# A change to a kernel

A Trainium2 kernel in raw Bass. Each change is traced through the code before it is run; then its result is given, and at the end why.

## The inputs

From the reference program:

~~~python
D_MODEL = 2048
BATCH = 1
SEQ = 512
DEPTH = 1
DEC_BATCH = 8
DEC_SEQ = 4
PAST_LEN = 4096
PAGE_SIZE = 128
MIX_WIDTH = D_MODEL
GROUP_WIDTH = MIX_WIDTH // 4
HEAD_DIM = 128
N_HEADS_GRP = GROUP_WIDTH // HEAD_DIM
CHUNK_A = 128
POOL_WINDOWS = (2, 4, 8, 16)
POOL_STATE = max(POOL_WINDOWS) - 1
MLSTM_CHUNK = 64
CONV_W = 3
D_FF = ((8 * D_MODEL // 3) + 127) // 128 * 128
N_MEM = 256
MEM_HEADS = 4
MEM_HEAD_DIM = 128
MEM_WIDTH = MEM_HEADS * MEM_HEAD_DIM
N_IN = 10 * GROUP_WIDTH + 2 * N_HEADS_GRP
EPS = 1e-6
kernel_name = 'hybrid_headgroup_decoder_step'
~~~

The reference program's inputs, by name, type and shape:

~~~text
x_prompt: float32 [1, 512, 2048]
x_sample: float32 [8, 4, 2048]
mem_prompt: float32 [1, 256, 2048]
state_pool: float32 [1, 8, 15, 512]
state_conv: float32 [1, 8, 2, 512]
state_mlstm_c: float32 [1, 8, 4, 128, 128]
state_mlstm_n: float32 [1, 8, 4, 128]
state_mlstm_m: float32 [1, 8, 4]
state_ffn_conv: float32 [1, 8, 2, 11008]
cache_mem_k: float32 [1, 8, 256, 4, 128]
cache_mem_v: float32 [1, 8, 256, 4, 128]
norm_mix: float32 [1, 2048]
w_in: float32 [1, 2048, 5128]
w_s: float32 [1, 4, 128, 128]
b_s: float32 [1, 4, 128]
w_pool: float32 [1, 4, 128, 128]
pool_scale: float32 [1, 512]
b_gate: float32 [1, 8]
mlstm_norm: float32 [1, 512]
w_dconv: float32 [1, 3, 512]
w_out: float32 [1, 2048, 2048]
mem_norm: float32 [1, 2048]
w_kv: float32 [1, 2048, 1024]
norm_cross: float32 [1, 2048]
w_q: float32 [1, 2048, 512]
w_o: float32 [1, 512, 2048]
norm_ffn: float32 [1, 2048]
w_up: float32 [1, 2048, 11008]
w_fconv: float32 [1, 3, 11008]
w_down: float32 [1, 5504, 2048]
final_norm: float32 [2048]
~~~

## The kernel

This version passes the check below. Parts that the changes do not touch are left out, as marked.

~~~python
from contextlib import ExitStack
import numpy as np
import concourse.bass as bass
from concourse import mybir
F32 = mybir.dt.float32
F32R = mybir.dt.float32r
ALU = mybir.AluOpType
ACT = mybir.ActivationFunctionType
AX = mybir.AxisListType
P = 128
D = 2048
KD = D // P
SEQ = 512
NB, NT = 8, 4
NS = NB * NT
T = SEQ + NS
TH = T // 2
H = 4
GW = H * P
NM = 256
MT = NM // P
DFF = 5504
JF = DFF // P
CH = SEQ // P
PST = 15
EPS = 1e-6
SCALE = float(P) ** -0.5
UB = 8
RING = 4
GRP = 8
NG = JF // GRP
REST = JF - NG * GRP
U_MEM, O_MEM = 0, 0
U_GATE, O_GATE = U_MEM + 2 * 8, O_MEM + 8
U_PRE, O_PRE = U_GATE + 2, O_GATE + 1
U_MIX, O_MIX = U_PRE + 2 * 2 * H, O_PRE + 2 * H
PAN = 8
U_OUT, O_OUT = U_MIX + 2 * PAN * H, O_MIX + PAN * H
U_Q, O_Q = U_OUT + 2 * KD, O_OUT + KD
U_O, O_O = U_Q + 2 * H, O_Q + H
U_FFN, O_FFN = U_O + KD // 2, O_O + KD
FU, FO = 2 * 2 * GRP + KD, 2 * GRP + KD
U_LAST, O_LAST = U_FFN + NG * FU, O_FFN + NG * FO
U_LDN, O_LDN = U_LAST + 4 * REST, O_LAST + 2 * REST
N_UNITS = U_LDN + KD // 2
C_ID, C_ONE, C_TRI = 0, P, 2 * P
C_STRI = 3 * P
C_BLK = C_STRI + NS
C_PF = C_BLK + NB
C_PW = C_PF + 4 * H
C_INV = C_PW + H
C_EPS = C_INV + (PST + 1) * H
N_CST = C_EPS + 2
V_MEM, V_MIX, V_CROSS, V_FFN, V_FIN = [KD * n for n in range(5)]
V_BG = 5 * KD
V_PS = V_BG + 1
V_MN = V_PS + H
V_DC = V_MN + H
N_VEC = V_DC + 3 * H
EP = PST + SEQ
ES = PST + NT
PEXT = EP + NB * ES
CP = 2 + SEQ
CS = 2 + NT
CEXT = CP + NB * CS
CV = CEXT - 2
class Index:
    def __init__(self, const, reg=None, step=0):
        self.const, self.reg, self.step = const, reg, step
    def __add__(self, k):
        return Index(self.const + k, self.reg, self.step)
    def __sub__(self, k):
        return self + (-k)
    def value(self):
        return self.const if self.reg is None else self.reg * self.step + self.const
    def mod(self, m):
        assert self.step % m == 0
        return self.const % m
    def over(self, m):
        assert self.step % m == 0
        return Index(self.const // m, self.reg, self.step // m)
    def times(self, m):
        return Index(self.const * m, self.reg, self.step * m)
class Chain:
    def __init__(self, eng, sem):
        self.eng, self.sem, self.at = eng, sem, Index(0)
    def __call__(self, ins):
        ins.then_inc(self.sem, 1)
        self.at = self.at + 1
        self.eng.wait_ge(self.sem, self.at.value())
    def enter(self, reg, per, first=0):
        self.start, self.per = self.at.const, per
        self.at = Index(self.at.const - first * per, reg, per)
    def leave(self, times, first=0):
        used = self.at.const - (self.start - first * self.per)
        assert used == self.per, f"links in a round: {used}, not {self.per}"
        self.at = Index(self.start + times * self.per)
class Place:
    def __init__(self, at, spans):
        self.at, self.spans = at, [list(s) for s in spans]
    def take(self, name, shape, dt=F32):
        n = -(-int(np.prod(shape[1:])) * 4 // 32) * 32
        for s in self.spans:
            if s[1] - s[0] >= n:
                s[0] += n
                return self.at(name, s[0] - n, shape, dt)
        raise ValueError(f"no room for {name}")
def build(nc, ins, outs):
    ctx = ExitStack()
    with ctx:
        def sem(name):
            return ctx.enter_context(nc.semaphore(name))
        base = -(-nc.sbuf_base // 64) * 64
        def at(name, offset, shape, dt=F32):
            return nc.alloc_sbuf_tensor_at(name, shape, dt, offset=base + offset)
        ACT_B, UNIT_B = KD * T * 4, UB * P * 4
        R_X = 0
        R_AH = R_X + ACT_B
        R_AL = R_AH + ACT_B
        R_Y = R_AL + ACT_B
        R_RAW = R_Y + ACT_B
        R_WH = R_RAW + RING * UNIT_B
        R_WL = R_WH + RING * UNIT_B
        R_CST = R_WL + RING * UNIT_B
        R_VEC = R_CST + -(-N_CST * 4 // 32) * 32
        R_RSTD = R_VEC + -(-N_VEC * 4 // 32) * 32
        R_SQA = R_RSTD + T * 4
        R_MKV = R_SQA + T * 4
        R_FREE = R_MKV + 2 * H * NM * 4
        R_END = (nc.sbuf_usable_end - base) // 32 * 32
        R_SQT = R_END - 2 * T * 4
# ... lines 132 to 138 left out
        kc_t = at("kc_t", R_Y, [P, H, NB, NM])
        h_hi = at("h_hi", R_Y, [P, GRP, T], F32R)
        h_lo = at("h_lo", R_Y + GRP * T * 4, [P, GRP, T], F32R)
# ... lines 142 to 148 left out
        mk_t = at("mk_t", R_MKV, [P, H, NM])
        mv_t = at("mv_t", R_MKV + H * NM * 4, [P, MT, GW])
        sq_tmp = at("sq_tmp", R_SQT, [P, 2, T])
        vt_mem = at("vt_mem", R_FREE, [P, H, NM])
        rstd_m = rstd[:, 0:NM]
# ... lines 154 to 191 left out
        q_t = at("q_t", R_FREE, [P, H, T])
        assert R_FREE + H * T * 4 <= R_END
        vc_t = at("vc_t", R_AH, [P, NB, MT, GW])
        assert NB * MT * GW * 4 <= ACT_B
        o_hi = at("o_hi", R_AL, [P, H, T], F32R)
        o_lo = at("o_lo", R_AL + H * T * 4, [P, H, T], F32R)
        cross = Place(at, [(R_AL + 2 * H * T * 4, R_Y)])
        prob = cross.take("prob", [P, H, NM])
        prob_t = cross.take("prob_t", [P, H * MT, P])
        q_pad = cross.take("q_pad", [P, H, NB, NS])
        top = cross.take("top", [P, H])
        neg_top = cross.take("neg_top", [P, H])
        p_sum = cross.take("p_sum", [P, H])
        p_inv = cross.take("p_inv", [P, H])
        ffn = Place(at, [(R_MKV, R_END)])
        f_state = ffn.take("f_state", [P, 2 * JF, 2 * NB + 2])
        f_taps = ffn.take("f_taps", [P, 2 * JF, 3])
        ext = [ffn.take(f"ext{n}", [P, CEXT]) for n in range(2)]
        cv = [ffn.take(f"cv{n}", [P, CEXT]) for n in range(2)]
        ps_out = ctx.enter_context(nc.psum_tensor("ps_out", [P, 4, 512], F32))
        ps_a = ctx.enter_context(nc.psum_tensor("ps_a", [P, 2, 512], F32))
        ps_b = ctx.enter_context(nc.psum_tensor("ps_b", [P, 2, 512], F32))
        b4, b5, b6, b7 = ps_a[:, 0, :], ps_a[:, 1, :], ps_b[:, 0, :], ps_b[:, 1, :]
        landed = [sem(f"landed{n}") for n in range(RING)]
        hi_ready = sem("hi_ready")
        lo_ready = sem("lo_ready")
        half_used = sem("half_used")
        evacuated = sem("evacuated")
# ... lines 220 to 277 left out
        pad_zero = sem("pad_zero")
        pad_ready = sem("pad_ready")
        scored = sem("scored")
        topped = sem("topped")
        exped = sem("exped")
        normed = sem("normed")
        turned = sem("turned")
        turn_a = sem("turn_a")
        turn_v = sem("turn_v")
        attended = sem("attended")
        o_hi_done = sem("o_hi_done")
        o_lo_done = sem("o_lo_done")
# ... lines 290 to 297 left out
        dve_order = sem("dve_order")
        wall, x_d = ins["wall"], ins["x"]
        scratch = nc.dram_tensor("gate_rows", (H, 3, T), F32, kind="Internal").ap()
        K_MEM, K_MIX, K_Y, K_CROSS, K_FFN = [KD * n for n in range(5)]
        S_MEM, S_MIX, S_CROSS, S_FFN, S_FIN = range(5)
        def halves(ap):
            return ap.rearrange("p (a b) -> p a b", a=2)
        def out_view(o):
            q = o.mod(2)
            return ps_out[:, 2 * q:2 * q + 2, 0:TH]
        def out_bank(o, n):
            return ps_out[:, 2 * o.mod(2) + n, :]
        def smp(ap, before):
            return ap[:, before + SEQ:before + SEQ + NB * (before + NT)].rearrange("p (b t) -> p b t", t=before + NT)
        def by_smp(ap):
            return ap.rearrange("p (b t) -> p b t", t=NT)
        def eps(n=P):
            return cst[0:n, C_EPS:C_EPS + 1]
# ... lines 316 to 334 left out
        def _(pool):
            n_stored = [0]
            def store(dst, src):
                pool.dma_start(dst, src).then_inc(stored, 16)
                n_stored[0] += 16
            def squares(group, n):
                if group:
                    pool.wait_ge(ssq, group)
                for k in range(KD):
                    c = group * KD + k
                    pool.wait_ge(sq_done, c + 1)
                    if k == 0:
                        nc.gpsimd.tensor_copy(sq_sum[:, 0:n], sq_tmp[:, c % 2, 0:n]).then_inc(sq_added, 1)
                    else:
                        pool.wait_ge(sq_added, c)
                        nc.gpsimd.tensor_tensor(sq_sum[:, 0:n], sq_sum[:, 0:n], sq_tmp[:, c % 2, 0:n],
                                                ALU.add).then_inc(sq_added, 1)
# ... lines 352 to 409 left out
            pool.wait_ge(act_hi, K_CROSS)
            pool.dma_start(kc_t[:, :, :, :], ins["k_cache"]).then_inc(kc_in, 16)
            squares(S_CROSS, T)
            pool.wait_ge(half_used, 2 * U_O)
            nc.gpsimd.memset(q_pad[:, :, :, :], 0.0).then_inc(pad_zero, 1)
            pool.dma_start(vc_t[:, :, :, :], ins["v_cache"]).then_inc(vc_in, 16)
            pool.wait_ge(attended, CH + 1)
            pool.wait_ge(stored, 32)
            pool.dma_start(f_state[:, :, 0:2 * NB], ins["ffn_st"]).then_inc(fs_in, 16)
# ... lines 419 to 432 left out
        def _(act):
            def split_hi(n):
                s = n.mod(RING)
                act.wait_ge(landed[s], (n.over(RING) + 1).times(16).value())
                if n.reg is not None or n.const >= RING:
                    act.wait_ge(half_used, (n - (RING - 1)).times(2).value())
                nc.scalar.activation(w_hi[:, s, :], w_raw[:, s, :], ACT.Copy).then_inc(hi_ready, 1)
            def splits(u, n=2):
                for k in range(n):
                    if u.reg is not None or u.const + 2 + k < N_UNITS:
                        split_hi(u + 2 + k)
            def square(c, src, n=T):
                if c >= 2:
                    act.wait_ge(sq_added, c - 1)
                nc.scalar.activation(sq_tmp[:, c % 2, 0:n], src, ACT.Square).then_inc(sq_done, 1)
            def rms_root(group, dst, n=T):
                act.wait_ge(ssq, group + 1)
                nc.scalar.activation(halves(dst), ps_b[:, :, 0:n // 2], ACT.Sqrt, bias=eps(),
                                     scale=1.0 / D).then_inc(root, 1)
            def act_chunks(u, src, dst, gain=None):
                for k in range(KD):
                    scale = 1.0 if gain is None else vec[:, gain + k:gain + k + 1]
                    nc.scalar.activation(dst[:, k, :], src[:, k, :], ACT.Copy, scale=scale).then_inc(act_hi, 1)
                    if k % 8 == 7:
                        split_hi(Index(u + 2 + k // 8))
# ... lines 458 to 485 left out
            def o_or_u(j):
                act.wait_ge(evacuated, O_PRE + j + 1)
                if j < H:
                    nc.scalar.activation(y_t[:, 2 * H + j, :], y_t[:, 2 * H + j, :], ACT.Sigmoid).then_inc(o_gate, 1)
                else:
                    nc.scalar.activation(y_t[:, j - H, :], y_t[:, j - H, :], ACT.Gelu_apprx_tanh).then_inc(u_act, 1)
# ... lines 492 to 512 left out
            with act.Fori(0, H) as h:
                i = Index(0, h, 1)
                def slot(j):
                    splits(Index(U_MIX + 2 * j, h, 2 * PAN))
# ... lines 517 to 537 left out
                act.wait_ge(va_tr, (i + 1).value())
                nc.scalar.activation(va_tok[:, 0:CH, :].rearrange("p c d -> p (c d)"), b4, ACT.Copy).then_inc(va_copied, 1)
                nc.scalar.activation(va_tok[0:NS, CH, :], b5[0:NS, 0:P], ACT.Copy).then_inc(va_copied, 1)
                nc.scalar.activation(q_in[:, 0:SEQ], b7, ACT.Sqrt, bias=eps(), scale=1.0 / P).then_inc(h_root, 1)
                nc.scalar.activation(q_in[:, SEQ:T], b6[:, 0:NS], ACT.Sqrt, bias=eps(), scale=1.0 / P).then_inc(h_root, 1)
            act.wait_ge(half_used, 2 * U_OUT)
            act.wait_ge(d_done, H)
            act.wait_ge(c_done, H)
# ... lines 546 to 548 left out
            for m in range(KD):
                if m:
                    splits(Index(U_OUT + 2 * m))
                act.wait_ge(evacuated, O_OUT + m + 1)
                square(S_CROSS * KD + m, x_t[:, m, :])
            act_chunks(U_Q, x_t, a_hi, V_CROSS)
            for m in range(1, H):
                splits(Index(U_Q + 2 * m))
                if m == 1:
                    rms_root(S_CROSS, rstd[:, :])
            for i in range(CH + 1):
                r = P if i < CH else NS
                act.wait_ge(topped, i + 1)
                if i:
                    act.wait_ge(turned, i)
                for h in range(H):
                    nc.scalar.activation(prob[0:r, h, :], ps_a[0:r, h // 2, h % 2 * NM:(h % 2 + 1) * NM], ACT.Exp,
                                         bias=neg_top[0:r, h:h + 1], scale=SCALE,
                                         accum_out=p_sum[0:r, h:h + 1]).then_inc(exped, 1)
                act.wait_ge(turned, i + 1)
                nc.scalar.activation(prob_t[:, 0:4, 0:r], b6.rearrange("p (n t) -> p n t", n=4)[:, :, 0:r],
                                     ACT.Copy).then_inc(turn_a, 1)
                act.wait_ge(attended, i + 1)
                nc.scalar.activation(o_hi[:, :, P * i:P * i + r], b4.rearrange("p (n t) -> p n t", n=4)[:, :, 0:r],
                                     ACT.Copy).then_inc(o_hi_done, 1)
            for m in range(KD):
                if m % 2 == 0:
                    splits(Index(U_O + m // 2), 1)
                act.wait_ge(evacuated, O_O + m + 1)
                square(S_FFN * KD + m, x_t[:, m, :])
            act_chunks(U_FFN, x_t, a_hi, V_FFN)
            def hidden(u0, j, c, first):
                if not (first and j == 0):
                    splits(u0 + 4 * j)
                if first and j == 0:
                    rms_root(S_FFN, rstd[:, :])
                act.wait_ge(g_conv, (c + 1).value())
                nc.scalar.activation(cv[0][:, 0:CEXT - 2], cv[0][:, 0:CEXT - 2], ACT.Silu).then_inc(g_silu, 1)
                splits(u0 + 4 * j + 2)
                act.wait_ge(h_prod, (c + 1).value())
                nc.scalar.activation(h_hi[:, j, 0:SEQ], cv[0][:, 0:SEQ], ACT.Copy).then_inc(h_hi_done, 1)
                nc.scalar.activation(by_smp(h_hi[:, j, SEQ:T]), smp(cv[0], 2)[:, :, 0:NT], ACT.Copy).then_inc(h_hi_done, 1)
            def group(u0, c0, first=False):
                for j in range(GRP):
                    hidden(u0, j, c0 + j, first)
                for m in range(KD):
                    splits(u0 + 4 * GRP + m, 1)
# ... lines 596 to 600 left out
            for m in range(KD):
                if m % 2 == 0:
                    splits(Index(U_LDN + m // 2), 1)
                act.wait_ge(evacuated, O_LDN + m + 1)
                square(S_FIN * KD + m, x_t[:, m, :])
            rms_root(S_FIN, rstd[:, :])
        @block.tensor
        def _(pe):
            def ident(n=P):
                return cst[0:n, C_ID:C_ID + n]
            def ones(n=P, m=P):
                return cst[0:n, C_ONE:C_ONE + m]
            def blocks(o, u, pairs, hi, lo, n, wait_chunk=None, chunk_each=1):
                s = u.mod(RING)
                pe.wait_ge(hi_ready, (u + 1).value())
                pe.wait_ge(lo_ready, (u + 1).value())
                for b, c, first, last, ends in pairs:
                    if wait_chunk is not None:
                        wait_chunk(c)
                    wh, wl = w_hi[:, s, P * b:P * b + P], w_lo[:, s, P * b:P * b + P]
                    terms = [(wh, hi), (wh, lo), (wl, hi)]
                    for t, (w, a) in enumerate(terms):
                        for k, m in enumerate(range(0, n[0] * n[1], n[1])):
                            ins_ = nc.tensor.matmul(out_bank(o, k)[:, 0:n[1]], w, a[:, c, m:m + n[1]],
                                                    start=first and t == 0, stop=last and t == 2)
                    if ends:
                        ins_.then_inc(half_used, 1)
            def free(o):
                if o.reg is not None or o.const >= 2:
                    pe.wait_ge(evacuated, (o - 1).value())
            def output(o, u, hi, lo, n=(2, TH), wait_chunk=None):
                free(o)
                for v in range(2):
                    pairs = [(b, UB * v + b, v == 0 and b == 0, v == 1 and b == UB - 1, b % 4 == 3)
                             for b in range(UB)]
                    blocks(o, u + v, pairs, hi, lo, n, wait_chunk)
            def chunk_waits(k0):
                def wait(c):
                    pe.wait_ge(act_hi, k0 + c + 1)
                    pe.wait_ge(act_lo, k0 + c + 1)
                return wait
            def sum_squares(group, n=T):
                pe.wait_ge(sq_added, (group + 1) * KD)
                for k in range(2):
                    m = nc.tensor.matmul(ps_b[:, k, 0:n // 2], ones(), sq_sum[:, k * n // 2:(k + 1) * n // 2],
                                         start=True, stop=True)
                m.then_inc(ssq, 1)
            pe.wait_ge(cst_in, 32)
            for o in range(8):
                output(Index(O_MEM + o), Index(U_MEM + 2 * o), m_hi, m_lo, (1, NM),
                       chunk_waits(K_MEM) if o == 0 else None)
                if o == 0:
                    sum_squares(S_MEM, NM)
            output(Index(O_GATE), Index(U_GATE), a_hi, a_lo, wait_chunk=chunk_waits(K_MIX))
            pe.wait_ge(evacuated, O_MEM + 8)
            for h in range(H):
                for m in range(MT):
                    t = nc.tensor.transpose(ps_a[:, m, P * h:P * h + P], vt_mem[:, h, P * m:P * m + P], ident())
            t.then_inc(mv_tr, 1)
            pe.wait_ge(root, S_MEM + 1)
            sum_squares(S_MIX)
            def gates_by_token():
                pe.wait_ge(g_exps, 3)
                pe.wait_ge(mv_ready, MT)
                for q, row in enumerate((a_row, b_row)):
                    for c in range(CH + 1):
                        r = P if c < CH else NS
                        n = (q * (CH + 1) + c) * H
                        t = nc.tensor.transpose(b4[0:r, n:n + H], row[:, P * c:P * c + r], ident(H))
                t.then_inc(g_tr, 1)
            def head(h, i):
                def slot(j):
                    output(i.times(PAN) + (O_MIX + j), i.times(2 * PAN) + (U_MIX + 2 * j), a_hi, a_lo)
# ... lines 674 to 733 left out
                nc.tensor.matmul(b6[:, 0:TH], wp_t[:, :], y_t[:, H + h, 0:TH], start=True, stop=True)
                nc.tensor.matmul(b7[:, 0:TH], wp_t[:, :], y_t[:, H + h, TH:T], start=True, stop=True).then_inc(mixed, 1)
            for j in range(2 * H):
                output(Index(O_PRE + j), Index(U_PRE + 2 * j), a_hi, a_lo)
# ... lines 738 to 750 left out
            for m in range(1, H):
                output(Index(O_Q + m), Index(U_Q + 2 * m), a_hi, a_lo)
            pe.wait_ge(evacuated, O_Q + H)
            pe.wait_ge(root, S_CROSS + 1)
            for i in range(CH + 1):
                r = P if i < CH else NS
                if i:
                    pe.wait_ge(o_lo_done, i)
                if i < CH:
                    for h in range(H):
                        s_m = nc.tensor.matmul(ps_a[:, h // 2, h % 2 * NM:(h % 2 + 1) * NM], q_t[:, h, P * i:P * i + P],
                                               mk_t[:, h, :], start=True, stop=True)
                else:
                    pe.wait_ge(pad_ready, 1)
                    pe.wait_ge(kc_in, 16)
                    for h in range(H):
                        for b in range(NB):
                            s_m = nc.tensor.matmul(ps_a[0:NS, h // 2, h % 2 * NM:(h % 2 + 1) * NM], q_pad[:, h, b, :],
                                                   kc_t[:, h, b, :], start=b == 0, stop=b == NB - 1)
                s_m.then_inc(scored, 1)
                pe.wait_ge(normed, i + 1)
                if i:
                    pe.wait_ge(turn_v, i)
                for h in range(H):
                    for m in range(MT):
                        n = h * MT + m
                        s_m = nc.tensor.transpose(ps_b[:, n // 4, n % 4 * P:n % 4 * P + r], prob[0:r, h, P * m:P * m + P],
                                                  ident(r))
                s_m.then_inc(turned, 1)
                pe.wait_ge(turn_a, i + 1)
                pe.wait_ge(turn_v, i + 1)
                if i < CH:
                    for h in range(H):
                        for m in range(MT):
                            s_m = nc.tensor.matmul(b4[:, P * h:P * h + P], mv_t[:, m, P * h:P * h + P],
                                                   prob_t[:, h * MT + m, :], start=m == 0, stop=m == MT - 1)
                else:
                    pe.wait_ge(vc_in, 16)
                    for h in range(H):
                        for b in range(NB):
                            for m in range(MT):
                                s_m = nc.tensor.matmul(b4[:, P * h + NT * b:P * h + NT * b + NT],
                                                       vc_t[:, b, m, P * h:P * h + P],
                                                       prob_t[:, h * MT + m, NT * b:NT * b + NT],
                                                       start=m == 0, stop=m == MT - 1)
                s_m.then_inc(attended, 1)
            pe.wait_ge(o_hi_done, CH + 1)
            pe.wait_ge(o_lo_done, CH + 1)
            for m in range(KD):
                free(Index(O_O + m))
# ... lines 801 to 804 left out
            sum_squares(S_FFN)
            def hidden_waits(c0):
                def wait(c):
                    pe.wait_ge(h_hi_done, (c0 + c + 1).times(2).value())
                    pe.wait_ge(h_lo_done, (c0 + c + 1).times(2).value())
                return wait
            def group(u0, o0, c0, first=0):
                for j in range(first, 2 * GRP):
                    output(o0 + j, u0 + 2 * j, a_hi, a_lo)
                for m in range(KD):
                    free(o0 + 2 * GRP + m)
                    blocks(o0 + 2 * GRP + m, u0 + 4 * GRP + m, [(b, b, b == 0, b == GRP - 1, b % 4 == 3) for b in range(GRP)],
                           h_hi, h_lo, (2, TH), hidden_waits(c0) if m == 0 else None)
            group(Index(U_FFN), Index(O_FFN), Index(0), first=1)
            with pe.Fori(1, NG) as g:
                group(Index(U_FFN, g, FU), Index(O_FFN, g, FO), Index(0, g, GRP))
            for j in range(2 * REST):
                output(Index(O_LAST + j), Index(U_LAST + 2 * j), a_hi, a_lo)
            for m in range(KD):
                free(Index(O_LDN + m))
                a = REST * (m % 2)
                blocks(Index(O_LDN + m), Index(U_LDN + m // 2),
                       [(a + c, c, c == 0, c == REST - 1, c == REST - 1) for c in range(REST)], h_hi, h_lo, (2, TH),
                       hidden_waits(Index(NG * GRP)) if m == 0 else None)
            sum_squares(S_FIN)
        @block.vector
        def _(dve):
# ... lines 832 to 834 left out
            def splits(u, n=2):
                for k in range(2, n + 2):
                    if u.reg is None and u.const + k >= N_UNITS:
                        continue
                    s = (u + k).mod(RING)
                    dve.wait_ge(hi_ready, (u + k + 1).value())
                    tt(w_lo[:, s, :], w_raw[:, s, :], w_hi[:, s, :], ALU.subtract).then_inc(lo_ready, 1)
            def chunk_lo(count, dst, src, hi, gain=None):
                dve.wait_ge(act_hi, count + 1)
                if gain is None:
                    tt(dst, src, hi, ALU.subtract).then_inc(act_lo, 1)
                else:
                    stt(dst, src, vec[:, gain:gain + 1], hi, ALU.mult, ALU.subtract).then_inc(act_lo, 1)
            def act_chunks(u, k0, src, gain=None):
                for k in range(KD):
                    chunk_lo(k0 + k, a_lo[:, k, :], src[:, k, :], a_hi[:, k, :], None if gain is None else gain + k)
                    if k % 8 == 7:
                        splits(Index(u + k // 8), 1)
            def inv_root(group, r):
                dve.wait_ge(root, group + 1)
                nc.vector.reciprocal(r, r).then_inc(rstd_ready, 1)
                dve.wait_ge(rstd_ready, group + 1)
            def summed(u):
                dve.wait_ge(half_used, (u + 1).times(2).value())
            def evac(o, u, dst):
                summed(u)
                tt(halves(dst), out_view(o), halves(rstd[:, :]), ALU.mult).then_inc(evacuated, 1)
            def evac_ext(o, u, dst, before):
                summed(u)
                tt(dst[:, before:before + TH], out_bank(o, 0)[:, 0:TH], rstd[:, 0:TH], ALU.mult)
                tt(dst[:, before + TH:before + SEQ], out_bank(o, 1)[:, 0:SEQ - TH], rstd[:, TH:SEQ], ALU.mult)
                tt(smp(dst, before)[:, :, before:before + NT], by_smp(out_bank(o, 1)[:, SEQ - TH:TH]),
                   by_smp(rstd[:, SEQ:T]), ALU.mult).then_inc(evacuated, 1)
                dve.wait_ge(evacuated, (o + 1).value())
            def add_to_x(o, m):
                tt(halves(x_t[:, m, :]), out_view(o), halves(x_t[:, m, :]), ALU.add).then_inc(evacuated, 1)
            def conv3(dst, src, taps):
                n = CEXT - 2
                link(ts(dst[:, 0:n], src[:, 0:n], taps(0), None, ALU.mult))
                link(stt(dst[:, 0:n], src[:, 1:n + 1], taps(1), dst[:, 0:n], ALU.mult, ALU.add))
                return stt(dst[:, 0:n], src[:, 2:n + 2], taps(2), dst[:, 0:n], ALU.mult, ALU.add)
# ... lines 876 to 879 left out
                if k % 8 == 7:
                    splits(Index(k // 8), 1)
            dve.wait_ge(sq_done, KD)
            inv_root(S_MEM, rstd_m)
            done = 0
            for o in range(8):
                u = U_MEM + 2 * o
                if o:
                    splits(Index(u))
                    for k in range(done, min(done + 3, KD)):
                        chunk_lo(K_MIX + k, a_lo[:, k, :], x_t[:, k, :], a_hi[:, k, :], V_MIX + k)
                    done = min(done + 3, KD)
                summed(Index(u + 1))
                dst = mk_t[:, o, :] if o < H else vt_mem[:, o - H, :]
                tt(dst, out_bank(Index(o), 0)[:, 0:NM], rstd_m, ALU.mult).then_inc(evacuated, 1)
            def scan(bufs, pad, shifts, op):
                a, b = bufs
                for s in shifts:
                    n = a.shape[2]
                    link(tt(b[:, :, pad:n], a[:, :, pad:n], a[:, :, pad - s:n - s], op))
                    a, b = b, a
                return a[:, :, pad:n]
            def by_chunk(row):
                return row.rearrange("p (c t) -> p c t", t=P)
            SHIFTS_P, SHIFTS_S = [1 << n for n in range(7)], [1, 2]
            def gates_1():
                dve.wait_ge(mv_ready, MT)
                for b in scan_p:
                    nc.vector.memset(b[:, :, 0:P // 2], 0.0)
                for b in scan_s:
                    nc.vector.memset(b[:, :, 0:2], 0.0)
                dve.wait_ge(evacuated, O_GATE + 1)
                link(ts(gate[:, :], gate[:, :], vec[:, V_BG:V_BG + 1], None, ALU.add))
                link(copy(b_row[:, :], gate[32:32 + H, :]))
                stt(f_row[:, :], b_row[:, :], -1.0, b_row[:, :], ALU.mult, ALU.min).then_inc(f_ready, 1)
                dve.wait_ge(f_exp, 1)
                ts(m_row[:, :], m_row[:, :], 1.0, None, ALU.add).then_inc(f_exp1, 1)
            def gates_2():
                dve.wait_ge(f_log, 1)
                lp, ls = scan_p[0][:, :, P // 2:], scan_s[0][:, :, 2:]
                stt(lp, by_chunk(b_row[:, 0:SEQ]), 0.0, by_chunk(w_row[:, 0:SEQ]), ALU.min, ALU.subtract)
                link(stt(ls, by_smp(b_row[:, SEQ:T]), 0.0, by_smp(w_row[:, SEQ:T]), ALU.min, ALU.subtract))
                bp = scan(scan_p, P // 2, SHIFTS_P, ALU.add)
                bs = scan(scan_s, 2, SHIFTS_S, ALU.add)
                copy(by_chunk(b_row[:, 0:SEQ]), bp)
                link(copy(by_smp(b_row[:, SEQ:T]), bs))
                link(tt(a_row[:, :], gate[0:H, :], b_row[:, :], ALU.subtract))
# ... lines 927 to 943 left out
            def gates_4():
                m_p, m_s = by_chunk(m_row[:, 0:SEQ]), by_smp(m_row[:, SEQ:T])
                ts(r3[:, 0, :], m_row[:, :], -1.0, None, ALU.mult)
                tt(by_chunk(r3[:, 1, 0:SEQ]), m_p, m_prev[:, :].unsqueeze(2).broadcast_to([H, CH, P]), ALU.subtract)
                tt(by_smp(r3[:, 1, SEQ:T]), m_s, ms_in[:, :].unsqueeze(2).broadcast_to([H, NB, NT]), ALU.subtract)
                link(tt(w_row[:, :], b_row[:, :], m_row[:, :], ALU.add))
                tt(by_chunk(b_row[:, 0:SEQ]), by_chunk(a_row[:, 0:SEQ]), m_p[:, :, P - 1:P].broadcast_to([H, CH, P]),
                   ALU.subtract)
                tt(by_smp(b_row[:, SEQ:T]), by_smp(a_row[:, SEQ:T]), m_s[:, :, NT - 1:NT].broadcast_to([H, NB, NT]),
                   ALU.subtract).then_inc(g_rows, 1)
# ... lines 954 to 969 left out
                def o_(j):
                    return i.times(PAN) + (O_MIX + j)
                def u_(j):
                    return i.times(2 * PAN) + (U_MIX + 2 * j)
                def col(t, n):
                    return t[:, bass.ds(h + n, 1)]
# ... lines 976 to 1091 left out
            LINKS = 25
# ... lines 1093 to 1109 left out
                if m:
                    splits(Index(U_Q + 2 * m))
                evac(Index(O_Q + m), Index(U_Q + 2 * m + 1), q_t[:, m, :])
            dve.wait_ge(pad_zero, 1)
            dve.wait_ge(evacuated, O_Q + H)
            for b in range(NB):
                m = copy(q_pad[:, :, b, NT * b:NT * b + NT], q_t[:, :, SEQ + NT * b:SEQ + NT * b + NT])
            m.then_inc(pad_ready, 1)
            for i in range(CH + 1):
                r = P if i < CH else NS
                dve.wait_ge(scored, i + 1)
                link(nc.vector.tensor_reduce(top[0:r, :], ps_a[0:r, :, :].rearrange("p a (h m) -> p (a h) m", m=NM),
                                             AX.X, ALU.max))
                ts(neg_top[0:r, :], top[0:r, :], -SCALE, None, ALU.mult).then_inc(topped, 1)
                dve.wait_ge(exped, H * (i + 1))
                link(nc.vector.reciprocal(p_inv[0:r, :], p_sum[0:r, :]))
                tt(prob[0:r, :, :], prob[0:r, :, :], p_inv[0:r, :].unsqueeze(2).broadcast_to([r, H, NM]), ALU.mult)\
                    .then_inc(normed, 1)
                dve.wait_ge(turned, i + 1)
                copy(prob_t[:, 4:8, 0:r], b7.rearrange("p (n t) -> p n t", n=4)[:, :, 0:r]).then_inc(turn_v, 1)
                dve.wait_ge(o_hi_done, i + 1)
                tt(o_lo[:, :, P * i:P * i + r], b4.rearrange("p (n t) -> p n t", n=4)[:, :, 0:r],
                   o_hi[:, :, P * i:P * i + r], ALU.subtract).then_inc(o_lo_done, 1)
            for m in range(KD):
                if m % 2 == 0:
                    splits(Index(U_O + m // 2), 1)
                dve.wait_ge(half_used, 2 * U_O + m + 1)
                add_to_x(Index(O_O + m), m)
            act_chunks(U_FFN, K_FFN, x_t, V_FFN)
            inv_root(S_FFN, rstd[:, :])
            dve.wait_ge(fs_in, 32)
            for e in ext:
                link(nc.vector.memset(e[:, 0:2], 0.0))
            def hidden(u0, o0, j, c, first):
                for k in range(2):
                    n = (c.times(2) + k).value()
# ... lines 1146 to 1164 left out
            def group(u0, o0, c0, first=False):
                for j in range(GRP):
                    hidden(u0, o0, j, c0 + j, first)
                for m in range(KD):
                    splits(u0 + (4 * GRP + m), 1)
                    summed(u0 + (4 * GRP + m))
                    add_to_x(o0 + (2 * GRP + m), m)
# ... lines 1172 to 1188 left out
    def cols(w, a):
        return w[:, a:a + P]
    def panel(w):
        k = w.shape[0] // P
        return w.reshape(k // UB, UB, P, P).transpose(0, 2, 1, 3).reshape(k // UB, P, UB * P)
    w_in, w_up, w_down, w_o = i["w_in"][0], i["w_up"][0], i["w_down"][0], i["w_o"][0]
    out = np.zeros((N_UNITS, P, UB * P), np.float32)
    at = 0
    def put(units):
        nonlocal at
        out[at:at + units.shape[0], :, 0:units.shape[2]] = units
        at += units.shape[0]
# ... lines 1201 to 1218 left out
    for c0 in range(0, JF, GRP):
# ... lines 1220 to 1251 left out
def by_feature(v):
    v = v.reshape(v.shape[:-1] + (v.shape[-1] // P, P))
    return np.ascontiguousarray(np.moveaxis(np.moveaxis(v, -1, 0), -1, 1))
def vectors(i):
    v = np.zeros((P, N_VEC), np.float32)
    for at, name in ((V_MEM, "mem_norm"), (V_MIX, "norm_mix"), (V_CROSS, "norm_cross"), (V_FFN, "norm_ffn")):
        v[:, at:at + KD] = by_feature(i[name][0])
    v[:, V_FIN:V_FIN + KD] = by_feature(i["final_norm"])
    v[0:H, V_BG] = i["b_gate"][0, 0:H]
    v[32:32 + H, V_BG] = i["b_gate"][0, H:2 * H]
    v[:, V_PS:V_PS + H] = by_feature(i["pool_scale"][0])
    v[:, V_MN:V_MN + H] = by_feature(i["mlstm_norm"][0])
    v[:, V_DC:V_DC + 3 * H] = by_feature(i["w_dconv"][0]).reshape(P, 3 * H)
    return v
def laid_out(i):
# ... lines 1267 to 1279 left out
    return {
# ... lines 1281 to 1288 left out
        "b_s": np.concatenate([np.tile(b_s, (1, CH)), np.tile(b_s[:, 0:NT], (1, NB))], axis=1),
# ... lines 1290 to 1299 left out
OUTPUTS = {
# ... lines 1301 to 1305 left out
def kernel(**inputs):
# ... lines 1307 to 1311 left out
    for name, a in laid_out(i).items():
        arrays["in_" + name] = a = np.ascontiguousarray(a)
        ins[name] = nc.dram_tensor("in_" + name, a.shape, mybir.dt.from_np(a.dtype), kind="ExternalInput").ap()
    for name, shape in OUTPUTS.items():
        outs[name] = nc.dram_tensor("out_" + name, shape, F32, kind="ExternalOutput").ap()
# ... lines 1317 to 1335 left out
~~~

## The check

Each version is built for the chip and then run in the instruction-level simulator with its race detector on. The run must end, and the outputs must be finite and agree with the reference within bounds. A version can fail by a data race, a semaphore race, a deadlock, NaN or inf, wrong values, a read of memory that it has not written, or a refusal by the build. The simulator fills memory that was never written with NaN and refuses most reads of bytes that still belong to an earlier tile.

## Change 1, to the kernel above

~~~diff
--- before.py
+++ after.py
@@ -192,17 +192,17 @@
         q_t = at("q_t", R_FREE, [P, H, T])
         assert R_FREE + H * T * 4 <= R_END
         vc_t = at("vc_t", R_AH, [P, NB, MT, GW])
-        assert NB * MT * GW * 4 <= ACT_B
+        assert NB * MT * GW * 4 + 2 * NB * NS * 4 <= ACT_B and MT * GW == H * NM
         o_hi = at("o_hi", R_AL, [P, H, T], F32R)
         o_lo = at("o_lo", R_AL + H * T * 4, [P, H, T], F32R)
         cross = Place(at, [(R_AL + 2 * H * T * 4, R_Y)])
-        prob = cross.take("prob", [P, H, NM])
-        prob_t = cross.take("prob_t", [P, H * MT, P])
-        q_pad = cross.take("q_pad", [P, H, NB, NS])
-        top = cross.take("top", [P, H])
-        neg_top = cross.take("neg_top", [P, H])
-        p_sum = cross.take("p_sum", [P, H])
-        p_inv = cross.take("p_inv", [P, H])
+        prob = [cross.take(f"prob{n}", [P, H, NM]) for n in range(2)]
+        prob_t = [cross.take(f"prob_t{n}", [P, H * MT, P]) for n in range(2)]
+        top = [cross.take(f"top{n}", [P, H]) for n in range(2)]
+        neg_top = [cross.take(f"neg_top{n}", [P, H]) for n in range(2)]
+        p_sum = [cross.take(f"p_sum{n}", [P, H]) for n in range(2)]
+        p_inv = [cross.take(f"p_inv{n}", [P, H]) for n in range(2)]
+        q_pad = [at("q_pad0", R_AL - 2 * NB * NS * 4, [P, 2, NB, NS]), at("q_pad1", R_RAW - 2 * NB * NS * 4, [P, 2, NB, NS])]
         ffn = Place(at, [(R_MKV, R_END)])
         f_state = ffn.take("f_state", [P, 2 * JF, 2 * NB + 2])
         f_taps = ffn.take("f_taps", [P, 2 * JF, 3])
@@ -212,6 +212,8 @@
         ps_a = ctx.enter_context(nc.psum_tensor("ps_a", [P, 2, 512], F32))
         ps_b = ctx.enter_context(nc.psum_tensor("ps_b", [P, 2, 512], F32))
         b4, b5, b6, b7 = ps_a[:, 0, :], ps_a[:, 1, :], ps_b[:, 0, :], ps_b[:, 1, :]
+        ps_score = [ps_a, ps_out[:, 2:4, :]]
+        ps_value = [ps_out[:, n, :].rearrange("p (h t) -> p h t", h=H) for n in range(2)]
         landed = [sem(f"landed{n}") for n in range(RING)]
         hi_ready = sem("hi_ready")
         lo_ready = sem("lo_ready")
@@ -411,7 +413,8 @@
             pool.dma_start(kc_t[:, :, :, :], ins["k_cache"]).then_inc(kc_in, 16)
             squares(S_CROSS, T)
             pool.wait_ge(half_used, 2 * U_O)
-            nc.gpsimd.memset(q_pad[:, :, :, :], 0.0).then_inc(pad_zero, 1)
+            for pad in q_pad:
+                nc.gpsimd.memset(pad[:, :, :, :], 0.0).then_inc(pad_zero, 1)
             pool.dma_start(vc_t[:, :, :, :], ins["v_cache"]).then_inc(vc_in, 16)
             pool.wait_ge(attended, CH + 1)
             pool.wait_ge(stored, 32)
@@ -556,20 +559,28 @@
                 splits(Index(U_Q + 2 * m))
                 if m == 1:
                     rms_root(S_CROSS, rstd[:, :])
+            def exps(i):
+                r = P if i < CH else NS
+                act.wait_ge(topped, i + 1)
+                if i >= 2:
+                    act.wait_ge(turned, i - 1)
+                for h in range(H):
+                    nc.scalar.activation(prob[i % 2][0:r, h, :], ps_score[i % 2][0:r, h // 2, h % 2 * NM:(h % 2 + 1) * NM],
+                                         ACT.Exp, bias=neg_top[i % 2][0:r, h:h + 1], scale=SCALE,
+                                         accum_out=p_sum[i % 2][0:r, h:h + 1]).then_inc(exped, 1)
+            exps(0)
+            exps(1)
             for i in range(CH + 1):
                 r = P if i < CH else NS
-                act.wait_ge(topped, i + 1)
-                if i:
-                    act.wait_ge(turned, i)
-                for h in range(H):
-                    nc.scalar.activation(prob[0:r, h, :], ps_a[0:r, h // 2, h % 2 * NM:(h % 2 + 1) * NM], ACT.Exp,
-                                         bias=neg_top[0:r, h:h + 1], scale=SCALE,
-                                         accum_out=p_sum[0:r, h:h + 1]).then_inc(exped, 1)
                 act.wait_ge(turned, i + 1)
-                nc.scalar.activation(prob_t[:, 0:4, 0:r], b6.rearrange("p (n t) -> p n t", n=4)[:, :, 0:r],
+                if i >= 2:
+                    act.wait_ge(attended, i - 1)
+                nc.scalar.activation(prob_t[i % 2][:, 0:4, 0:r], b6.rearrange("p (n t) -> p n t", n=4)[:, :, 0:r],
                                      ACT.Copy).then_inc(turn_a, 1)
+                if i + 2 <= CH:
+                    exps(i + 2)
                 act.wait_ge(attended, i + 1)
-                nc.scalar.activation(o_hi[:, :, P * i:P * i + r], b4.rearrange("p (n t) -> p n t", n=4)[:, :, 0:r],
+                nc.scalar.activation(o_hi[:, :, P * i:P * i + r], ps_value[i % 2][:, :, 0:r],
                                      ACT.Copy).then_inc(o_hi_done, 1)
             for m in range(KD):
                 if m % 2 == 0:
@@ -610,7 +621,7 @@
                 return cst[0:n, C_ID:C_ID + n]
             def ones(n=P, m=P):
                 return cst[0:n, C_ONE:C_ONE + m]
-            def blocks(o, u, pairs, hi, lo, n, wait_chunk=None, chunk_each=1):
+            def blocks(o, u, pairs, hi, lo, n, wait_chunk=None, late=False):
                 s = u.mod(RING)
                 pe.wait_ge(hi_ready, (u + 1).value())
                 pe.wait_ge(lo_ready, (u + 1).value())
@@ -623,6 +634,8 @@
                         for k, m in enumerate(range(0, n[0] * n[1], n[1])):
                             ins_ = nc.tensor.matmul(out_bank(o, k)[:, 0:n[1]], w, a[:, c, m:m + n[1]],
                                                     start=first and t == 0, stop=last and t == 2)
+                        if late and t == 0:
+                            ins_.then_inc(half_used, 1)
                     if ends:
                         ins_.then_inc(half_used, 1)
             def free(o):
@@ -649,7 +662,7 @@
             for o in range(8):
                 output(Index(O_MEM + o), Index(U_MEM + 2 * o), m_hi, m_lo, (1, NM),
                        chunk_waits(K_MEM) if o == 0 else None)
-                if o == 0:
+                if o == 1:
                     sum_squares(S_MEM, NM)
             output(Index(O_GATE), Index(U_GATE), a_hi, a_lo, wait_chunk=chunk_waits(K_MIX))
             pe.wait_ge(evacuated, O_MEM + 8)
@@ -752,48 +765,54 @@
                 output(Index(O_Q + m), Index(U_Q + 2 * m), a_hi, a_lo)
             pe.wait_ge(evacuated, O_Q + H)
             pe.wait_ge(root, S_CROSS + 1)
-            for i in range(CH + 1):
-                r = P if i < CH else NS
-                if i:
-                    pe.wait_ge(o_lo_done, i)
+            def scores(i):
+                bank = ps_score[i % 2]
+                if i >= 2:
+                    pe.wait_ge(exped, H * (i - 1))
                 if i < CH:
                     for h in range(H):
-                        s_m = nc.tensor.matmul(ps_a[:, h // 2, h % 2 * NM:(h % 2 + 1) * NM], q_t[:, h, P * i:P * i + P],
-                                               mk_t[:, h, :], start=True, stop=True)
+                        m = nc.tensor.matmul(bank[:, h // 2, h % 2 * NM:(h % 2 + 1) * NM], q_t[:, h, P * i:P * i + P],
+                                             mk_t[:, h, :], start=True, stop=True)
                 else:
                     pe.wait_ge(pad_ready, 1)
                     pe.wait_ge(kc_in, 16)
                     for h in range(H):
                         for b in range(NB):
-                            s_m = nc.tensor.matmul(ps_a[0:NS, h // 2, h % 2 * NM:(h % 2 + 1) * NM], q_pad[:, h, b, :],
-                                                   kc_t[:, h, b, :], start=b == 0, stop=b == NB - 1)
-                s_m.then_inc(scored, 1)
+                            m = nc.tensor.matmul(bank[0:NS, h // 2, h % 2 * NM:(h % 2 + 1) * NM], q_pad[h // 2][:, h % 2, b, :],
+                                                 kc_t[:, h, b, :], start=b == 0, stop=b == NB - 1)
+                m.then_inc(scored, 1)
+            scores(0)
+            scores(1)
+            for i in range(CH + 1):
+                r = P if i < CH else NS
                 pe.wait_ge(normed, i + 1)
-                if i:
-                    pe.wait_ge(turn_v, i)
                 for h in range(H):
                     for m in range(MT):
                         n = h * MT + m
-                        s_m = nc.tensor.transpose(ps_b[:, n // 4, n % 4 * P:n % 4 * P + r], prob[0:r, h, P * m:P * m + P],
-                                                  ident(r))
-                s_m.then_inc(turned, 1)
+                        t = nc.tensor.transpose(ps_b[:, n // 4, n % 4 * P:n % 4 * P + r],
+                                                prob[i % 2][0:r, h, P * m:P * m + P], ident(r))
+                t.then_inc(turned, 1)
+                if i + 2 <= CH:
+                    scores(i + 2)
                 pe.wait_ge(turn_a, i + 1)
                 pe.wait_ge(turn_v, i + 1)
+                if i >= 2:
+                    pe.wait_ge(o_lo_done, i - 1)
+                value = ps_value[i % 2]
                 if i < CH:
                     for h in range(H):
                         for m in range(MT):
-                            s_m = nc.tensor.matmul(b4[:, P * h:P * h + P], mv_t[:, m, P * h:P * h + P],
-                                                   prob_t[:, h * MT + m, :], start=m == 0, stop=m == MT - 1)
+                            v = nc.tensor.matmul(value[:, h, :], mv_t[:, m, P * h:P * h + P],
+                                                 prob_t[i % 2][:, h * MT + m, :], start=m == 0, stop=m == MT - 1)
                 else:
                     pe.wait_ge(vc_in, 16)
                     for h in range(H):
                         for b in range(NB):
                             for m in range(MT):
-                                s_m = nc.tensor.matmul(b4[:, P * h + NT * b:P * h + NT * b + NT],
-                                                       vc_t[:, b, m, P * h:P * h + P],
-                                                       prob_t[:, h * MT + m, NT * b:NT * b + NT],
-                                                       start=m == 0, stop=m == MT - 1)
-                s_m.then_inc(attended, 1)
+                                v = nc.tensor.matmul(value[:, h, NT * b:NT * b + NT], vc_t[:, b, m, P * h:P * h + P],
+                                                     prob_t[i % 2][:, h * MT + m, NT * b:NT * b + NT],
+                                                     start=m == 0, stop=m == MT - 1)
+                v.then_inc(attended, 1)
             pe.wait_ge(o_hi_done, CH + 1)
             pe.wait_ge(o_lo_done, CH + 1)
             for m in range(KD):
@@ -808,13 +827,22 @@
                     pe.wait_ge(h_hi_done, (c0 + c + 1).times(2).value())
                     pe.wait_ge(h_lo_done, (c0 + c + 1).times(2).value())
                 return wait
+            def down2(o, u, wait):
+                for m in range(2):
+                    free(o + m)
+                    blocks(o + m, u + m, [(b, b, b == 0, False, m == 0 and b == 3) for b in range(GRP - 1)],
+                           h_hi, h_lo, (2, TH), wait if m == 0 else None)
+                for m in range(2):
+                    blocks(o + m, u + m, [(GRP - 1, GRP - 1, False, True, True)], h_hi, h_lo, (2, TH),
+                           wait if m == 0 else None, late=m == 1)
             def group(u0, o0, c0, first=0):
                 for j in range(first, 2 * GRP):
                     output(o0 + j, u0 + 2 * j, a_hi, a_lo)
-                for m in range(KD):
+                down2(o0 + 2 * GRP, u0 + 4 * GRP, hidden_waits(c0))
+                for m in range(2, KD):
                     free(o0 + 2 * GRP + m)
                     blocks(o0 + 2 * GRP + m, u0 + 4 * GRP + m, [(b, b, b == 0, b == GRP - 1, b % 4 == 3) for b in range(GRP)],
-                           h_hi, h_lo, (2, TH), hidden_waits(c0) if m == 0 else None)
+                           h_hi, h_lo, (2, TH))
             group(Index(U_FFN), Index(O_FFN), Index(0), first=1)
             with pe.Fori(1, NG) as g:
                 group(Index(U_FFN, g, FU), Index(O_FFN, g, FO), Index(0, g, GRP))
@@ -880,7 +908,10 @@
                 if k % 8 == 7:
                     splits(Index(k // 8), 1)
             dve.wait_ge(sq_done, KD)
-            inv_root(S_MEM, rstd_m)
+            def mem_out(o):
+                summed(Index(U_MEM + 2 * o + 1))
+                dst = mk_t[:, o, :] if o < H else vt_mem[:, o - H, :]
+                tt(dst, out_bank(Index(o), 0)[:, 0:NM], rstd_m, ALU.mult).then_inc(evacuated, 1)
             done = 0
             for o in range(8):
                 u = U_MEM + 2 * o
@@ -889,9 +920,11 @@
                     for k in range(done, min(done + 3, KD)):
                         chunk_lo(K_MIX + k, a_lo[:, k, :], x_t[:, k, :], a_hi[:, k, :], V_MIX + k)
                     done = min(done + 3, KD)
-                summed(Index(u + 1))
-                dst = mk_t[:, o, :] if o < H else vt_mem[:, o - H, :]
-                tt(dst, out_bank(Index(o), 0)[:, 0:NM], rstd_m, ALU.mult).then_inc(evacuated, 1)
+                if o == 1:
+                    inv_root(S_MEM, rstd_m)
+                    mem_out(0)
+                if o:
+                    mem_out(o)
             def scan(bufs, pad, shifts, op):
                 a, b = bufs
                 for s in shifts:
@@ -1110,26 +1143,40 @@
                 if m:
                     splits(Index(U_Q + 2 * m))
                 evac(Index(O_Q + m), Index(U_Q + 2 * m + 1), q_t[:, m, :])
-            dve.wait_ge(pad_zero, 1)
+            def tops(i):
+                r = P if i < CH else NS
+                dve.wait_ge(scored, i + 1)
+                link(nc.vector.tensor_reduce(top[i % 2][0:r, :], ps_score[i % 2][0:r, :, :].rearrange("p a (h m) -> p (a h) m", m=NM),
+                                             AX.X, ALU.max))
+                ts(neg_top[i % 2][0:r, :], top[i % 2][0:r, :], -SCALE, None, ALU.mult).then_inc(topped, 1)
+            def over_sum(i):
+                r = P if i < CH else NS
+                dve.wait_ge(exped, H * (i + 1))
+                link(nc.vector.reciprocal(p_inv[i % 2][0:r, :], p_sum[i % 2][0:r, :]))
+                tt(prob[i % 2][0:r, :, :], prob[i % 2][0:r, :, :], p_inv[i % 2][0:r, :].unsqueeze(2).broadcast_to([r, H, NM]),
+                   ALU.mult).then_inc(normed, 1)
             dve.wait_ge(evacuated, O_Q + H)
+            tops(0)
+            tops(1)
+            over_sum(0)
+            dve.wait_ge(pad_zero, 2)
             for b in range(NB):
-                m = copy(q_pad[:, :, b, NT * b:NT * b + NT], q_t[:, :, SEQ + NT * b:SEQ + NT * b + NT])
+                for k in range(2):
+                    m = copy(q_pad[k][:, :, b, NT * b:NT * b + NT], q_t[:, 2 * k:2 * k + 2, SEQ + NT * b:SEQ + NT * b + NT])
             m.then_inc(pad_ready, 1)
             for i in range(CH + 1):
                 r = P if i < CH else NS
-                dve.wait_ge(scored, i + 1)
-                link(nc.vector.tensor_reduce(top[0:r, :], ps_a[0:r, :, :].rearrange("p a (h m) -> p (a h) m", m=NM),
-                                             AX.X, ALU.max))
-                ts(neg_top[0:r, :], top[0:r, :], -SCALE, None, ALU.mult).then_inc(topped, 1)
-                dve.wait_ge(exped, H * (i + 1))
-                link(nc.vector.reciprocal(p_inv[0:r, :], p_sum[0:r, :]))
-                tt(prob[0:r, :, :], prob[0:r, :, :], p_inv[0:r, :].unsqueeze(2).broadcast_to([r, H, NM]), ALU.mult)\
-                    .then_inc(normed, 1)
                 dve.wait_ge(turned, i + 1)
-                copy(prob_t[:, 4:8, 0:r], b7.rearrange("p (n t) -> p n t", n=4)[:, :, 0:r]).then_inc(turn_v, 1)
+                if i >= 2:
+                    dve.wait_ge(attended, i - 1)
+                copy(prob_t[i % 2][:, 4:8, 0:r], b7.rearrange("p (n t) -> p n t", n=4)[:, :, 0:r]).then_inc(turn_v, 1)
+                if i + 1 <= CH:
+                    over_sum(i + 1)
+                if i + 2 <= CH:
+                    tops(i + 2)
                 dve.wait_ge(o_hi_done, i + 1)
-                tt(o_lo[:, :, P * i:P * i + r], b4.rearrange("p (n t) -> p n t", n=4)[:, :, 0:r],
-                   o_hi[:, :, P * i:P * i + r], ALU.subtract).then_inc(o_lo_done, 1)
+                tt(o_lo[:, :, P * i:P * i + r], ps_value[i % 2][:, :, 0:r], o_hi[:, :, P * i:P * i + r], ALU.subtract)\
+                    .then_inc(o_lo_done, 1)
             for m in range(KD):
                 if m % 2 == 0:
                     splits(Index(U_O + m // 2), 1)
~~~

### Trace

1. Hunks, in order.
 - Cross buffers: `prob`, `prob_t`, `top`, `neg_top`, `p_sum`, `p_inv` become pairs. `q_pad` becomes two tiles at the tails of R_AH and R_Y.
 - PSUM: `ps_score` = banks 4-5 or 2-3, `ps_value` = bank 0 or 1.
 - Pool: two memsets, two `pad_zero` increments.
 - ACT: `exps(i)` runs ahead by two rounds.
 - PE `blocks`: `chunk_each` dropped, `late` added, an extra `half_used` increment.
 - PE memory phase: `sum_squares(S_MEM)` moves after output 1.
 - PE attention: `scores(i)` runs ahead.
 - PE `down2`: the first two down units are interleaved.
 - DVE memory phase: `mem_out(0)` moves into trip 1.
 - DVE attention: `tops` and `over_sum` run ahead.

2. Space. ACT_B = 16·544·4 = 34816. `vc_t` takes 8·2·512·4 = 32768 and each pad 2·8·32·4 = 2048, so the assert reads 34816 <= 34816 and holds; 2·512 = 4·256 also holds. `kc_t` is 32768 from R_Y, so `q_pad1` at R_Y+32768 starts just after it. The `cross` span is 34816 − 17408 = 17408. Two `prob` (8192), two `prob_t` (8192) and eight small tiles of 32 (256) make 16640. It fits, with 768 bytes spare.

3. Do the pads overwrite live bytes? `q_pad0` covers the tail of the a_hi region, read by the Q matmuls. Pool holds `pool.wait_ge(half_used, 2 * U_O)`, so those have finished. `q_pad1` covers the tail of the R_Y region. The out-projection units that consume it come before U_O, and the copies that split it precede those matmuls. The next writers are `h_lo` (slot 7 ends at R_Y+34816) and a_hi for the FFN. Both follow the O projection, which PE starts after `o_lo_done` reaches 5, after the last pad read. Other tiles in R_Y are in omitted lines. On the printed lines the bytes are free.

4. Pad fill. DVE waits `pad_zero` 2, so both memsets are complete. It makes 16 copies; pad k takes heads 2k and 2k+1, matching `q_pad[h // 2][:, h % 2, b, :]`. The increment sits on the final copy, on an engine that is a strict FIFO. PE waits `pad_ready` 1 in `scores(4)`, ahead of its first pad read.

5. Attention startup. PE waits `evacuated` O_Q+4 and `root`, so banks 0-3 and 6-7 are empty. `scores(0)` fills banks 4-5, `scores(1)` banks 2-3; `scored` is 2. DVE `tops(0)`, `tops(1)` bring `topped` to 2. ACT `exps(0)`, `exps(1)` bring `exped` to 8. `over_sum(0)` needs 4 and gives `normed` 1. No wait points backward.

6. Trip 0. PE transposes, `turned` 1, then `scores(2)` waits `exped` 4·1. ACT reaches `turn_a` 1, then `exps(2)` needs `topped` 3. DVE gives `turn_v` 1, `over_sum(1)` needs `exped` 8, then `tops(2)` needs `scored` 3. PE issued `scores(2)` before waiting on the turns, so this is supplied. ACT `exps(2)` goes on, PE gives `attended` 1, ACT `o_hi_done` 1, DVE `o_lo_done` 1.

7. Trip 2: `normed` 3 came from DVE trip 1 after `exped` 12. PE transposes, then `scores(4)` needs `exped` 12, `pad_ready` and `kc_in`; all precede without PE. Turns wait `attended` 1; value bank 0 waits `o_lo_done` 1. DVE `over_sum(3)` needs `exped` 16 from `exps(3)`, issued in ACT trip 1 after `topped` 4; `tops(4)` needs `scored` 5. Trip 4: `normed` 5 comes from DVE trip 3 after `exped` 20, which ACT trip 2 supplies. The `i + 2 <= CH` guards stop after round 4 on all three engines. No cycle.

8. Reuse of buffers.
 - Score banks: `scores(i)` waits `exped` 4(i−1), ending `exps(i-2)`, which itself follows `topped`, hence the DVE reduction. Both readers are out.
 - `prob` and `p_sum`: `exps(i)` waits `turned` i−1; that transpose followed `normed` i−1, after the reciprocal and product of round i−2.
 - `neg_top`: `tops(i)` follows `over_sum(i-1)`, which waited `exped` 4i. For `tops(2)` that is 8, after round 0 read it.
 - `p_inv`: `over_sum(i)` follows `turned` i, beyond the product of i−2.
 - `prob_t`: both writers wait `attended` i−1.

9. Removed waits. The old `turn_v` wait before transposes was for b7 of ps_b and repeated one that PE had already made in trip i−1. In the new order PE at the end of trip i−1 waited `turn_a` i and `turn_v` i before round i's transposes, covering both b6 and b7. The old `o_lo_done` i wait protected b4; values now use banks 0/1 with `o_lo_done` i−1, freeing the bank of i−2. ACT reads it before DVE does through `o_hi_done`. The PSUM collision rule of the Trainium skill is kept: at no point do two engines share a bank unordered.

10. Accumulation bits. Groups in one bank run one after another: the sample scores complete b=0..7 for a head before the next head starts. A later start clears bits, not data, as the PSUM page of the Trainium skill states, so completed heads survive. For the samples, 8·4 = 32 columns are written and 0:r reads 32.

11. Memory phase. Is output 1 available before `root`? Units 0-3 are split by the end of the chunk loops (DVE's `splits(Index(k // 8), 1)` gives 2 and 3), and `free` does not bind for o=1. So `ssq` arrives. DVE trip 1 first splits units 4 and 5; ACT's hi split for 5 waits `half_used` 4, units 0 and 1 complete, so the earlier `chunk_lo` writes still follow output 0. Then `mem_out(0)` waits 4 and `mem_out(1)` waits 8. PE output 2 waits `evacuated` 1, given by `mem_out(0)`. The ACT memory section is omitted; it could block through a wait on that evacuation, and none is printed.

12. `down2`. Outputs o and o+1 have opposite parity, so the two open groups use different bank pairs. Pass one covers chunks 0-6, pass two chunk 7 with stop. Counts: unit u gets one at b=3 and one in pass two; u+1 then gets one at its t=0 and one at t=2. The total is 4, and unit u's even value comes only when u has finished. ACT's split of u+4 needs that value, so no weight slot is overwritten while pass two still reads it.

13. Does holding unit u+1 early block? ACT `hidden` for j=7 splits u0+32 and u0+33, needing units through u0+29 only. DVE's group loop starts its splits at u0+34, so 33 was split within `hidden`, whose body is partly omitted. `free(o+1)` needs the j=7 up output evacuated, also before `h_prod`. Chunks 0-6 for m=1 were awaited by m=0, chunk 7 in pass two. FU=48 keeps slots by RING=4, and FO=32 keeps parity in the loop.

14. Other points. `chunk_each` has no use in the printed body or calls. The DMA of `f_state` over `mk_t` waits `attended` 5, after all matmul reads of q_t, mk_t and mv_t, and `stored` 32 for the earlier stores. Link totals in attention stay one per reduction and one per reciprocal. At the O projection, `o_lo_done` 5 implies all score and value banks have been read.

15. Weighing. No fault was reached. The riskiest new access is the score write into banks 2-3 or 4-5 ahead of the previous round, closed by `pe.wait_ge(exped, H * (i - 1))`. Next is the interleaved `half_used` count, closed by the order of the `late` and `ends` increments. What remains is omitted ACT and layout lines. The forecast is a pass.

Verdict before the run: it passes the check (chance of passing: 87 in 100).

### Result

The version passed the check.

## Why change 1 passed

A near version failed with a data race:

~~~text
RaceCondition: Single-core race (core 0)
WRITE(top_112) without proper synchronization with prior op READ(top_112) which is DVE instruction #634, but this WRITE is only synchronized with DVE instructions through #633.
Prior Instruction I-12969 : DVE TensorScalarPtr wait:S[dve_order]>=135 out=[dt.float32@neg_top0_113_set:[[4, 128], [1, 4]]] in=[dt.float32@top_112_set:[[4, 128], [1, 4]], -0.08838834764831845] op0=AluOpType.mult reverse0=False op1=AluOpType.bypass reverse1=False apply_transpose=False is_tensor_scalar_addr=False is_scalar_tensor_tensor=False is_tensor_tensor_scan=False negate_second_output=False  update:S[topped]++1
[cut]
~~~

From that version to this one:

~~~diff
--- before.py
+++ after.py
@@ -199,8 +199,8 @@
         prob = [cross.take(f"prob{n}", [P, H, NM]) for n in range(2)]
         prob_t = [cross.take(f"prob_t{n}", [P, H * MT, P]) for n in range(2)]
-        top = cross.take("top", [P, H])
+        top = [cross.take(f"top{n}", [P, H]) for n in range(2)]
         neg_top = [cross.take(f"neg_top{n}", [P, H]) for n in range(2)]
         p_sum = [cross.take(f"p_sum{n}", [P, H]) for n in range(2)]
-        p_inv = cross.take("p_inv", [P, H])
+        p_inv = [cross.take(f"p_inv{n}", [P, H]) for n in range(2)]
         q_pad = [at("q_pad0", R_AL - 2 * NB * NS * 4, [P, 2, NB, NS]), at("q_pad1", R_RAW - 2 * NB * NS * 4, [P, 2, NB, NS])]
         ffn = Place(at, [(R_MKV, R_END)])
@@ -1147,12 +1147,12 @@
                 r = P if i < CH else NS
                 dve.wait_ge(scored, i + 1)
-                link(nc.vector.tensor_reduce(top[0:r, :], ps_score[i % 2][0:r, :, :].rearrange("p a (h m) -> p (a h) m", m=NM),
+                link(nc.vector.tensor_reduce(top[i % 2][0:r, :], ps_score[i % 2][0:r, :, :].rearrange("p a (h m) -> p (a h) m", m=NM),
                                              AX.X, ALU.max))
-                ts(neg_top[i % 2][0:r, :], top[0:r, :], -SCALE, None, ALU.mult).then_inc(topped, 1)
+                ts(neg_top[i % 2][0:r, :], top[i % 2][0:r, :], -SCALE, None, ALU.mult).then_inc(topped, 1)
             def over_sum(i):
                 r = P if i < CH else NS
                 dve.wait_ge(exped, H * (i + 1))
-                link(nc.vector.reciprocal(p_inv[0:r, :], p_sum[i % 2][0:r, :]))
-                tt(prob[i % 2][0:r, :, :], prob[i % 2][0:r, :, :], p_inv[0:r, :].unsqueeze(2).broadcast_to([r, H, NM]),
+                link(nc.vector.reciprocal(p_inv[i % 2][0:r, :], p_sum[i % 2][0:r, :]))
+                tt(prob[i % 2][0:r, :, :], prob[i % 2][0:r, :, :], p_inv[i % 2][0:r, :].unsqueeze(2).broadcast_to([r, H, NM]),
                    ALU.mult).then_inc(normed, 1)
             dve.wait_ge(evacuated, O_Q + H)
~~~

The easiest break was in `tops(0)` and `tops(1)`, which DVE issues back to back. In each, `link` waits only for the reduce. The `ts` that reads `top` increments `topped`, which DVE does not wait on.

With a single `top`, the reduce of `tops(1)` overwrites the tile that the `ts` of `tops(0)` reads. The near version's message names that read: TensorScalarPtr I-12969, DVE instruction #634, `top_112` in, `neg_top0_113` out. The write was ordered only through #633, likely the linked reduce. The message does not print the writer; `tops(1)` is likely.

The passing version gives each parity its own tile: `top = [cross.take(f"top{n}", [P, H]) for n in range(2)]`. Reuse two rounds later is ordered through other engines. `exps(i-2)` waits `topped` i−1, `scores(i)` does `pe.wait_ge(exped, H * (i - 1))`, and DVE waits `scored` i+1 before the reduce. For `tops(2)` that is `topped` 1, `exped` 4, `scored` 3.

The rule comes from the message: program order on DVE does not order a write behind an earlier read. The `p_inv` pair is not what the message blames. By the code, one `p_inv` would also be ordered, through `normed` and `turned` (not run). Whether the chip would corrupt the single `top` is not settled.

The trace in hindsight. Steps 5 to 8 decided the pass, but they missed the place that broke nearby. Step 8 checks reuse of score banks, `prob`, `p_sum`, `neg_top`, `p_inv` and `prob_t`, yet not `top`. Step 5 runs "`tops(0)`, `tops(1)` bring `topped` to 2" without asking what separates them. Step 15's line, `pe.wait_ge(exped, H * (i - 1))`, does also order reuse of `top`, though the trace does not say so.

Step 7 is false in "all precede without PE": `exped` 12 needs `scored` 3 and `turned` 1, which PE supplies earlier.

Steps 3, 11 and 13 rested partly on left-out lines (R_Y's earlier users, ACT's memory section, `hidden`). The pass settles those doubts for the simulator.

To carry over. When a software-pipelined change issues two rounds of a helper back to back on one engine, check every small scratch tile for a wait that covers its last reader before the next round's write, since a link on the producer does not cover the reader.
